# A change to a kernel

A Trainium2 kernel in Tile. Each change is traced through the code before it is run; then its result is given, and at the end why.

## The inputs

From the reference program:

~~~python
D_MODEL = 1024
BATCH = 1
SEQ = 256
DEPTH = 2
HEAD_DIM = 64
A_Q_HEADS = 8
A_KV_HEADS = 2
A_GROUP = A_Q_HEADS // A_KV_HEADS
WINDOW = 128
BLOCK = 128
ROPE_THETA = 500000.0
ROPE_DIM = HEAD_DIM // 4
A_WIDTH = A_Q_HEADS * HEAD_DIM
KV_WIDTH = A_KV_HEADS * HEAD_DIM
B_GROUPS = 8
B_GROUP_DIM = 64
B_WIDTH = B_GROUPS * B_GROUP_DIM
CHUNK = 128
EVEN_IN_WIDTH = A_WIDTH + 2 * KV_WIDTH + 2 * B_WIDTH
EVEN_MIX_WIDTH = A_WIDTH + B_WIDTH
POOL_WINDOWS = (2, 4, 8, 16)
POOL_GROUPS = len(POOL_WINDOWS)
POOL_WIDTH = D_MODEL
POOL_GROUP_DIM = POOL_WIDTH // POOL_GROUPS
MEM_LEN = 256
X_HEADS = 4
X_HEAD_DIM = D_MODEL // X_HEADS
N_EXPERTS = 16
N_EXPERT_GROUPS = 4
EXPERTS_PER_GROUP = N_EXPERTS // N_EXPERT_GROUPS
TOP_K = 2
D_EXPERT = D_MODEL // 2
ALPHA = (2.0 * DEPTH) ** 0.25
BETA = (8.0 * DEPTH) ** -0.25
LN_EPS = 1e-5
GRID_W = 64
CTX_LEN = 256
N_MIXERS = 3
Q_BLOCK = 128
ROPE_BASE = 10000.0
NORM_EPS = 1e-6
DIFF_DH = 64
DIFF_HEADS = D_MODEL // (2 * DIFF_DH)
def setup_inputs(seed=0):
    out = dict(first_inputs(seed))
    for name, value in second_inputs(seed + 1).items():
        if name != "x":
            out[name + "_2"] = value
    return out
def setup_inputs(seed=0):
    import zlib
    import numpy as np
    out = dict(_drawn_inputs(seed))
    spreads = {}
    factors = {'l0_sinks': 8.0,
     'l0_sgu_ln_b': 5.392,
     'ada_b_2': 3.25,
     'norm1_g_2': 8.0,
     'norm2_g_2': 6.848,
     'diff_q_norm_2': 8.0,
     'diff_k_norm_2': 8.0,
     'diff_lambda_q1_2': 64.0,
     'diff_lambda_k1_2': 64.0,
     'diff_lambda_q2_2': 8.0,
     'diff_lambda_k2_2': 8.0,
     'diff_subln_2': 8.0,
     'gqa_q_norm_2': 8.0,
     'gqa_k_norm_2': 8.0}
    for name, (base, spread) in spreads.items():
        noise = np.random.default_rng([zlib.crc32(name.encode()), seed]).standard_normal(out[name].shape)
        drawn = base * np.exp(spread * noise) if base else spread * noise
        out[name] = jnp.asarray(drawn.astype(out[name].dtype))
    for name, factor in factors.items():
        out[name] = (out[name] * factor).astype(out[name].dtype)
    return out
~~~

## The kernel

This version passes the check below. Parts that the changes do not touch are left out, as marked.

~~~python
import math
from contextlib import ExitStack
import numpy as np
import concourse.bass as bass
import concourse.tile as tile
from concourse import mybir
F32 = mybir.dt.float32
F32R = mybir.dt.float32r
I32 = mybir.dt.int32
AF = mybir.ActivationFunctionType
OP = mybir.AluOpType
AX = mybir.AxisListType.X
PSUM = bass.MemoryType.PSUM
# ... lines 14 to 26 left out
def _axial(n_tokens, head_dim):
# ... lines 28 to 30 left out
    half = head_dim // 2
    inv = np.float32(10000.0) ** (-np.arange(0, half, 2, dtype=np.float32) / np.float32(half))
# ... lines 33 to 36 left out
    sgn = np.concatenate([-np.ones(half // 2), np.ones(half // 2)] * 2)
# ... lines 38 to 80 left out
        for nh in range(2):
# ... lines 82 to 85 left out
def prepare(inputs):
# ... lines 87 to 107 left out
    for idx in range(5):
        l, i = divmod(idx, 3)
        for s, nm in enumerate("gb"):
            prm[:, P_LN + 16 * idx + 8 * s:P_LN + 16 * idx + 8 * s + 8] = _cols(f[f"l{l}_ln{i + 1}_{nm}"])
# ... lines 112 to 132 left out
        for nm in ("gate", "up"):
# ... lines 134 to 166 left out
def build(nc, tc, A, out):
    order = []
    for plan in (True, False):
        null = _Null()
        with ExitStack() as ctx:
            if plan:
                _build(null, null, null, null, ctx, order, True)
            else:
                ctx.enter_context(tc.manual_schedule())
                _build(nc, tc, A, out, ctx, order, False)
def _build(nc, tc, A, out, ctx, order, plan):
    V, S, T, G = nc.vector, nc.scalar, nc.tensor, nc.gpsimd
    pool = lambda n, **kw: ctx.enter_context(tc.tile_pool(name=n, bufs=1, **kw))
    cp, wp, bp, sp, dp = pool("cst"), pool("wts"), pool("big"), pool("sml"), pool("dram", space=bass.MemoryType.DRAM)
    pp = pool("ps", space=PSUM)
    def big(shape, dt, nm):
        return bp.tile(shape, dt, tag="big", name=nm, bufs=8)
    def q4(shape, dt, nm):
        return bp.tile(shape, dt, tag="q4", name=nm, bufs=7)
# ... lines 186 to 189 left out
    def sm(n, nm, dt=F32):
        return sp.tile([128, n], dt, tag="sm" if n <= 8 else "sm2", name=nm, bufs=24 if n <= 8 else 12)
    def mm(shape, nm="mm", tag="A"):
        return pp.tile(shape, F32, tag=tag, name=nm, bufs=3)
    def tp(shape, nm="tp", tag="tp"):
# ... lines 195 to 201 left out
        return wp.tile([128, 2048], F32, tag="raw", name="raw", bufs=3)
    def split(hi, lo, src, E=V, H=None):
        (H.tensor_copy if H else S.copy)(hi, src)
# ... lines 205 to 208 left out
            hi = wp.tile([128, 1024], F32R, tag="wh", name="wh", bufs=6)
# ... lines 210 to 213 left out
    class Stream:
        used, split, loaded, limit, lo, age, whole = 0, 0, 0, 2, (V, V), 0, 2
        spare = {"w": 0, "big": 0, "x": 0, "q": 0, "raw": 3}
        def room(self):
            n = dict(self.spare)
# ... lines 219 to 222 left out
            return next((k for k in n if n[k] > 0), None)
        def load(self, upto):
            while not plan and self.loaded < min(upto, len(order)):
# ... lines 226 to 228 left out
                name, j, _ = order[self.loaded]
                self.loaded += 1
                src = A[name][j]
                if kind in "xqw":
                    raw = [xt_("spare") if kind == "x" else q4([128, 1024], F32, "spare") if kind == "q" else
                           wp.tile([128, 1024], F32, tag=("wh", "wl")[h], name="spare", bufs=6) for h in range(2)]
                    for h in range(2):
                        nc.sync.dma_start(raw[h], src[:, 1024 * h:1024 * h + 1024])
                else:
                    raw = big([128, 2048], F32, "spare") if kind == "big" else rawt()
# ... lines 239 to 241 left out
        def fill(self, upto):
            while not plan and self.split < min(upto, len(order)):
                self.load(self.split + 1)
                r, kind, _ = self.raws.pop(0)
                whole = order[self.split][2]
                self.ready.append(r if whole else halves_of(r))
                if whole:
                    self.held.append(kind)
                self.split += 1
        def get(self, name, j, raw=False):
# ... lines 252 to 255 left out
            assert order[self.used] == (name, j, raw)
            self.fill(self.used + 1)
            self.used += 1
# ... lines 259 to 261 left out
        def ahead(self, n=2):
# ... lines 263 to 265 left out
            while not plan and self.split < len(order):
                ready = [o[2] for o in order[self.used:self.split]]
# ... lines 268 to 272 left out
                self.fill(self.split + 1)
            self.load(len(order))
    W = Stream()
    W.ready, W.raws, W.held = [], [], []
    def mm3(ps, sh, sl, mh, ml, start, stop_):
        T.matmul(ps, sh, mh, start=start, stop=False)
        T.matmul(ps, sh, ml, start=False, stop=False)
        T.matmul(ps, sl, mh, start=False, stop=stop_)
    def rsqrt(v, n, nm, V=V):
# ... lines 282 to 284 left out
        for _ in range(3):
# ... lines 286 to 291 left out
            if V is G:
# ... lines 293 to 297 left out
    def tm_half(pss, ts_, xh, xl, halves, k0, nk, width=512):
        per = 1024 // width
        for i, (hi, lo) in enumerate(halves):
            for t in ts_:
                for kk in range(per):
                    k = k0 + i * per + kk
                    c = slice(kk * width, (kk + 1) * width)
                    mm3(pss[t], xh(k, t), xl(k, t), hi[:, c], lo[:, c], k == 0, k == nk - 1)
    def tm_w(name, js, xh, xl, T_=2, tag="A", ahead=2, mid=None):
        pss = [mm([128, 512], f"{name}{t}", tag) for t in range(T_)]
        for i, j in enumerate(js):
# ... lines 309 to 312 left out
            tm_half(pss, range(T_), xh, xl, ws, 4 * i, 8)
        return pss
    def fm_chunk(name, j, xh, xl, nm):
        ps = mm([128, 2, 256], nm)
        ws = W.get(name, j)
        W.ahead()
        for h, (hi, lo) in enumerate(ws):
            for k in range(8):
                c = slice(k * 128, k * 128 + 128)
                T.matmul(ps[:, h], hi[:, c], xh[:, k], start=k == 0, stop=False)
                T.matmul(ps[:, h], hi[:, c], xl[:, k], start=False, stop=False)
                T.matmul(ps[:, h], lo[:, c], xh[:, k], start=False, stop=k == 7)
# ... lines 325 to 327 left out
    def ln_gb(idx, nm):
        gb = big([128, 2, 1024], F32, nm + "gb")
        G.dma_start(gb, A["lngb"][idx].to_broadcast([128, 2048]).rearrange("p (a b) -> p a b", a=2))
# ... lines 331 to 362 left out
    def add_ln(idx, x_old, wname, xh, xl, nm, before, between, after, mid=None):
        gb = ln_gb(idx, nm)
        tt = big([128, 2, 1024], F32, nm + "tt")
        st = [sm(16, nm + "st") for _ in range(2)]
        pss, hs = ln_first(tt, st, x_old, wname, xh, xl, mid)
        for t in range(2):
            tm_half(pss, (t,), xh, xl, hs, 0, 8)
# ... lines 370 to 380 left out
    def ln_acc(tt, st, x_old, t, nh, ps, mid=None):
# ... lines 382 to 386 left out
    def ln_first(tt, st, x_old, wname, xh, xl, mid=None):
        pss = tm_w(wname, (0, 1), xh, xl, mid=mid)
        for t in range(2):
            ln_acc(tt, st, x_old, t, 0, pss[t])
        pss = [mm([128, 512], f"{wname}n{t}", "B") for t in range(2)]
# ... lines 392 to 394 left out
    def add_ln_router(l, x_old, wname, xh, xl, nm):
        gb = ln_gb(3 * l + 1, nm)
        tt = big([128, 2, 1024], F32, nm + "tt")
        st = [sm(16, nm + "st") for _ in range(2)]
        pss, hs = ln_first(tt, st, x_old, wname, xh, xl)
# ... lines 400 to 416 left out
        def unit(t):
# ... lines 418 to 420 left out
            S.copy(zh[:, t], tt[:, t])
# ... lines 422 to 427 left out
        S.activation(gb, gb, AF.Copy, scale=ALPHA)
        tm_half(pss, (0,), xh, xl, hs[:2], 0, 8)
        turn(0, 0)
        turned(0, 0)
        tm_half(pss, (0,), xh, xl, hs[2:], 4, 8)
        ln_acc(tt, st, x_old, 0, 1, pss[0])
        stats.append(ln_moments(nm, st[0]))
        tm_half(pss, (1,), xh, xl, hs[:2], 0, 8)
        turn(1, 0)
        turned(1, 0)
        tm_half(pss, (1,), xh, xl, hs[2:3], 4, 8)
# ... lines 439 to 441 left out
        low(0, G)
        tm_half(pss, (1,), xh, xl, hs[3:], 6, 8)
# ... lines 444 to 461 left out
    lists = [dp.tile([8, 128, 8], F32, name=f"lists{l}") for l in range(2)]
    gscr = [[dp.tile([16, 128], F32, name=f"gscr{l}{i}") for i in range(2)] for l in range(2)]
    ada_rows = []
    def ada_half(l, j, r, tag):
# ... lines 466 to 468 left out
        ps = ada_rows[0]
# ... lines 470 to 476 left out
        S.copy(row, ps)
# ... lines 478 to 491 left out
    def ada_gain(l, half):
        a = ada[l][:, 3 * half + 1]
        g = prm[:, (P_N1, P_N2)[half] + 8 * l:(P_N1, P_N2)[half] + 8 * l + 8]
        for c in range(2):
            V.scalar_tensor_tensor(a[:, c], a[:, c], 1.0, g, op0=OP.add, op1=OP.mult)
    def ada_gate(l, half, tag):
        p = mm([128, 128], "gT", tag)
        T.transpose(p[:16], ada[l][:, 3 * half + 2].rearrange("p x k -> p (x k)"), ident)
        gr = s2([128, 128], F32, "gr")
        V.tensor_copy(gr[:16], p[:16])
        G.dma_start(gscr[l][half], gr[:16])
    def gate_row(l, i, c):
        g = q4([128, 1024], F32, "gate") if i == 0 else big([128, 2, 1024], F32, "gate")[:, 0]
        src = gscr[l][i][8 * c:8 * c + 8].rearrange("k p -> (k p)")[None, :]
        G.dma_start(g, src.to_broadcast([128, 1024]))
# ... lines 507 to 509 left out
    def ada_go(n=1, tag="A"):
        for _ in range(n):
            ada_step()
            if ada_todo:
                ada_half(*ada_todo.pop(0), tag)
                W.load(len(order))
# ... lines 516 to 523 left out
        raw = W.get("memT", 0, True)
# ... lines 525 to 528 left out
    xh, xl = big([128, 8, 256], F32R, "xTh"), big([128, 8, 256], F32R, "xTl")
# ... lines 530 to 533 left out
    else:
        W.used = W.split = W.loaded = 1
        rx, rwk = rawt(), rawt()
        wkv = [(wp.tile([128, 1024], F32R, tag="wh", name="wh", bufs=6),
                wp.tile([128, 1024], F32R, tag="wl", name="wl", bufs=6)) for _ in range(2)]
        rxv = rx.rearrange("p (k c) -> p k c", k=8)
        for q in range(4):
            c = slice(512 * q, 512 * q + 512)
            nc.sync.dma_start(rx[:, c], A["xT"][:, c])
            nc.sync.dma_start(rwk[:, c], A["w_in0"][0][:, c])
        for q in range(4):
            d, c = (slice(None), slice(2 * q, 2 * q + 2)), slice(512 * (q % 2), 512 * (q % 2) + 512)
            split(xh[d], xl[d], rxv[d])
# ... lines 547 to 549 left out
    tm_half(pkv, (0, 1), fmt(xh), fmt(xl), wkv, 0, 8, 256)
    W.load(2)
    nc.sync.dma_start(posi, A["pos"])
    nc.sync.dma_start(cst, A["cst"])
# ... lines 554 to 567 left out
    V.tensor_tensor(rc, rc, ang, op=OP.max)
# ... lines 569 to 573 left out
    for t in range(2):
        V0v = V0[:, t].rearrange("p (h d e) -> p h d e", h=2, d=2)
        vsrc = pkv[t][:, 128:].rearrange("p (h e) -> p h e", h=2)
        for d in range(2):
            S.copy(V0v[:, :, d], vsrc)
        qk = q4([128, 12, 64], F32, "qk")
        V.tensor_copy(qk[:, 8:10], pkv[t][:, :128].rearrange("p (h e) -> p h e", h=2))
        qks.append(qk)
    pq = tm_w("w_in0", (1, 2), fmt(xh), fmt(xl))
    msk = q4([128, 1024], F32, "msk")[:, :M_N]
    nc.sync.dma_start(msk, A["msk"])
    nc.sync.dma_start(prm, A["prm"])
    nc.sync.dma_start(rows, A["rows"][:, :R_LAM].to_broadcast([128, R_LAM]))
    kds = []
    for t in range(2):
        qk = qks[t]
        S.copy(qk[:, :8].rearrange("p h e -> p (h e)"), pq[t])
# ... lines 591 to 602 left out
    ug = q4([128, 2, 8, 64], F32, "ug")
    pbu = tm_w("w_in0", (3, 4), fmt(xh), fmt(xl))
    wg = q4([128, 8, 128], F32, "wg")
    nc.sync.dma_start(wg, A["sguwT"].rearrange("p (g t) -> p g t", g=8))
    rw = s2([128, 128], F32, "rwraw")
    nc.sync.dma_start(rw, A["router"])
    qkT = big([128, 6, 256], F32, "qkT")
    for t in range(2):
        for half in range(2):
            n = 4 if half == 0 else 2
            p = tp([128, 4, 128])
            for i in range(n):
                src = qks[t][:, 2 * i:2 * i + 2].rearrange("p h e -> p (h e)") if half == 0 else \
                    kds[t][:, i].rearrange("p d e -> p (d e)")
                T.transpose(p[:, i], src, ident)
            S.copy(qkT[:, 4 * half:4 * half + n, t * 128:(t + 1) * 128], p[:, :n])
# ... lines 619 to 638 left out
        V.tensor_tensor(m, m, sink, op=OP.max)
# ... lines 640 to 651 left out
    W.limit = 0
    vt = q4([128, 2, 8, 64], F32, "vt")
    trio = cp.tile([128, 2, 128], F32R, name="trio")
    S.copy(trio, msk[:, M_TRI:M_TRI + 256].rearrange("p (a b) -> p a b", a=2))
    rwhl, rwgb, raff = [], [], []
    for l in range(2):
        hl, gb = cp.tile([128, 8, 32], F32R, name=f"rwhl{l}"), s2([128, 8, 32], F32, "rwgb")
        for i in range(2):
            c = P_LN + 16 * (3 * l + 1) + 8 * i
            G.tensor_tensor(gb[:, :, 16 * i:16 * i + 16], rw.rearrange("p (k e) -> p k e", k=8),
                            prm[:, c:c + 8][:, :, None].to_broadcast([128, 8, 16]), op=OP.mult)
        split(hl[:, :, :16], hl[:, :, 16:], gb[:, :, :16], G, G)
# ... lines 664 to 675 left out
    pbv = tm_w("w_in0", (5, 6), fmt(xh), fmt(xl))
    W.limit = 2
    memh, meml = load_mem(V, V)
    W.ahead(1)
    normed(0)
    for t in range(2):
        S.activation(vt[:, t].rearrange("p g c -> p (g c)"), pbv[t], AF.Gelu_apprx_tanh)
    normed(1)
    def mem_k(l, j, kT):
        ps = fm_chunk(f"xk{l}", j, memh, meml, "memk")
        S.copy(kT[:, 2 * j:2 * j + 2], ps)
    def mem_v(l, nh, vm):
        pss = [mm([128, 512], f"memv{t}") for t in range(2)]
        for i in range(2):
            ws = W.get(f"xv{l}", 2 * nh + i)
            W.ahead()
# ... lines 692 to 703 stand in the diff
    vg = q4([128, 8, 2, 64], F32, "vg")
    units = [(0, 0, 0), (0, 1, 0), (1, 0, 0), (1, 0, 1), (1, 1, 0), (1, 1, 1)]
    PTs, po0 = {}, {}
    def turn0(u):
        t, kh, kc = units[u]
        p = tp([128, 4, 128])
        for i in range(4):
            T.transpose(p[:, i], Scs[t][:, kh * 4 + i, kc * 128:(kc + 1) * 128], ident)
        PTs[u] = s2([128, 4, 128], F32, "PT0")
        S.copy(PTs[u], p)
    def values0(u):
# ... lines 715 to 724 left out
    def gate_norm():
# ... lines 726 to 729 left out
        V.tensor_reduce(mu, vf, axis=AX, op=OP.add)
        V.tensor_scalar_mul(mu, mu, 1.0 / 64)
        V.tensor_tensor(vf, vf, bc(mu), op=OP.subtract)
        sq = q4([128, 16, 64], F32, "sq")
        S.activation(sq, vf, AF.Square)
        yield
        V.tensor_reduce(var, sq, axis=AX, op=OP.add)
        V.tensor_scalar(var, var, 1.0 / 64, LN_EPS, op0=OP.mult, op1=OP.add)
        r = rsqrt(var, 16, "sgr")
        V.tensor_tensor(vf, vf, bc(r), op=OP.mult)
        yield
        V.tensor_tensor(vt, vt, gb(0), op=OP.mult)
        V.tensor_tensor(vg.rearrange("p g t c -> p t g c"), vt, gb(1), op=OP.add)
        yield
    gn = gate_norm()
    mem_k(0, 0, kT)
# ... lines 746 to 748 left out
    next(gn)
    sg_gb = q4([128, 2, 512], F32, "sggb")
    nc.sync.dma_start(sg_gb, A["sguln"].to_broadcast([128, 1024]).rearrange("p (a b) -> p a b", a=2))
    mem_k(0, 1, kT)
# ... lines 753 to 756 left out
    next(gn)
    x = [xt_(f"x{t}") for t in range(2)]
    for t in range(2):
        nc.sync.dma_start(x[t], A["x"][t])
    mem_k(0, 2, kT)
# ... lines 762 to 765 left out
    next(gn)
    mem_k(0, 3, kT)
    values0(4)
    values0(5)
    pmx = [mm([128, 4, 2, 64], "pmx", "B") for _ in range(2)]
# ... lines 771 to 790 left out
    def cross(l, x, xh, xl, kT, vm, mid):
        qT = big([128, 8, 256], F32, "xqT")
        for j in range(4):
            ps = fm_chunk(f"xq{l}", j, xh, xl, "xq")
            S.copy(qT[:, 2 * j:2 * j + 2], ps)
            if j % 2:
                ada_go()
        PT = big([128, 2, 4, 256], F32, "xPT")
        Ps = {}
        for t in range(2):
            ts_ = slice(t * 128, t * 128 + 128)
            mx, sums = sm(4, "xmx"), sm(4, "xsum")
            for hp in range(2):
                ps = mm([128, 2, 256], "xs", "B")
                for i in range(2):
                    for kc in range(2):
                        T.matmul(ps[:, i], qT[:, 4 * hp + 2 * i + kc, ts_], kT[:, 4 * hp + 2 * i + kc],
# ... lines 808 to 810 left out
                P = Ps[t, hp] = s2([128, 2, 256], F32, "xP")
# ... lines 812 to 818 left out
        for _ in mid:
            pass
        for t in range(2):
            ts_ = slice(t * 128, t * 128 + 128)
            for hp in range(2):
                p = tp([128, 2, 2, 128])
                for mc in range(2):
                    for i in range(2):
                        T.transpose(p[:, mc, i], Ps[t, hp][:, i, mc * 128:mc * 128 + 128], ident)
                for mc in range(2):
                    (S.copy if mc else V.tensor_copy)(PT[:, mc, 2 * hp:2 * hp + 2, ts_], p[:, mc])
        W.ahead()
        oh, ol = big([128, 8, 256], F32R, "xoh"), big([128, 8, 256], F32R, "xol")
        for h in range(4):
            ps = mm([128, 2, 256], "xo", "B")
# ... lines 834 to 840 stand in the diff
        kf, r, p, sc = (sm(n, "ex" + c) for c in "krps")
        V.tensor_scalar(kf, d, 1.44269504088896341, 12582912.0, op0=OP.mult, op1=OP.add)
        V.tensor_scalar_add(kf, kf, -12582912.0)
        V.scalar_tensor_tensor(r, kf, -0.693359375, d, op0=OP.mult, op1=OP.add)
        V.scalar_tensor_tensor(r, kf, 2.12194440e-4, r, op0=OP.mult, op1=OP.add)
        V.tensor_scalar_mul(p, r, 1.9875691500e-4)
        for c in (1.3981999507e-3, 8.3334519073e-3, 4.1665795894e-2, 1.6666665459e-1, 5.0000001201e-1, 1.0):
            V.scalar_tensor_tensor(p, p, c, r, op0=OP.add, op1=OP.mult)
        V.tensor_scalar(sc.bitcast(I32), kf, 127.0, 8388608.0, op0=OP.add, op1=OP.mult)
        V.scalar_tensor_tensor(e, p, 1.0, sc, op0=OP.add, op1=OP.mult)
    def gather(l, k, ps, zh, zl, P, dst):
# ... lines 852 to 856 left out
        S.activation(dst, ps, AF.Identity, scale=prm[:, c:c + 1], bias=prm[:, c + 8:c + 9])
    def route(l, x):
        tt, zh, zl, lg, low, affine = x
        W.spare.update(w=5, x=2, big=2)
        W.whole = 16
# ... lines 862 to 865 left out
        V.tensor_reduce(mx, r3(lg), axis=AX, op=OP.max)
        for t in range(2):
            V.tensor_scalar(r3(d)[:, t], r3(lg)[:, t], mx[:, t:t + 1], -87.0, op0=OP.subtract, op1=OP.max)
        ada_go(2)
        exp_exact(e, d, 32)
        den = sm(2, "rden")
        V.tensor_reduce(den, r3(e), axis=AX, op=OP.add)
        V.reciprocal(den, den)
        V.tensor_tensor(r3(sc), r3(e), b16(den), op=OP.mult)
        V.tensor_tensor(r3(bi), r3(sc), rows[:, None, R_BIAS:R_BIAS + 16].to_broadcast([128, 2, 16]), op=OP.add)
        ada_go(2)
# ... lines 877 to 880 left out
        V.tensor_tensor(gt, b_o, b_s, op=OP.is_gt)
        V.tensor_tensor(eq, b_o, b_s, op=OP.is_equal)
        V.tensor_tensor(eq, eq, tri4, op=OP.mult)
        V.tensor_tensor(gt, gt, eq, op=OP.add)
        rank, sel, bs, gs = sm(32, "rank"), sm(32, "sel"), sm(32, "bs"), sm(8, "gs")
        V.tensor_reduce(g4(rank), gt, axis=AX, op=OP.add)
        V.tensor_scalar(sel, rank, 2.0, None, op0=OP.is_lt)
        V.tensor_tensor(bs, bi, sel, op=OP.mult)
        V.tensor_reduce(gs, g4(bs), axis=AX, op=OP.add)
# ... lines 890 to 892 left out
        V.tensor_reduce(gm, gs2, axis=AX, op=OP.max)
# ... lines 894 to 896 left out
        V.tensor_reduce(gm, ge2, axis=AX, op=OP.max)
        V.tensor_tensor(gsel2, ge2, b4(gm), op=OP.is_equal)
        W.limit = 0
# ... lines 900 to 907 left out
        tot = mm([128, 16], "tot", "A")
# ... lines 909 to 912 left out
        V.tensor_reduce(ofi, tot, axis=AX, op=OP.max)
        V.tensor_scalar(ofint, ofi, SLOTS + 0.5, None, op0=OP.is_gt)
        pm = sm(32, "posm")
        V.scalar_tensor_tensor(pm, pos, 1.0, eself, op0=OP.add, op1=OP.mult)
        Pm = [q4([128, 2, 512], F32R, "Pm") for _ in range(2)]
# ... lines 918 to 925 left out
        V.tensor_tensor(comb, sc, eself, op=OP.mult)
        V.tensor_reduce(cd, r3(comb), axis=AX, op=OP.add)
        V.reciprocal(cd, cd)
        V.tensor_tensor(r3(comb), r3(comb), b16(cd), op=OP.mult)
        listed(1)
        xg = [[big([128, 4, 512], F32, "xg") for _ in range(2)], []]
        def gather_half(h, ks, tags="AB"):
            if not xg[h]:
                xg[h] += [big([128, 4, 512], F32, "xg") for _ in range(2)]
            for k in ks:
                gather(l, k, mm([128, 512], "gat", tags[k % 2]), zh, zl, Pm[h], xg[h][k // 4][:, k % 4])
        W.limit = 2
# ... lines 938 to 940 left out
    def hidden_T(hm):
# ... lines 942 to 945 left out
        S.copy(hT, p)
# ... lines 947 to 950 left out
        V.scalar_tensor_tensor(hm, pu, cgc, sg, op0=OP.mult, op1=OP.mult)
        return hm
    def out_split(po):
        oh, ol = q4([128, 1024], F32R, "oh"), q4([128, 1024], F32R, "ol")
        for nh in range(2):
# ... lines 956 to 958 left out
    def scatter(oh, ol, lhs, tt, t, tags=("tp", "B")):
        for nh in range(2):
# ... lines 961 to 965 left out
    def overflow(l, ofint, pm, comb, tt, zh, zl):
        if plan:
            return
        v0 = nc.values_load(ofint[:1, 0:1], min_val=0, max_val=1)
        with tc.If(v0 > 0):
            both, P2, PT2 = s2([128, 16, 4], F32, "both"), s2([128, 2, 128], F32R, "P2"), s2([128, 2, 128], F32R, "PT2")
            x2, h2 = big([128, 2, 1024], F32, "x2"), big([128, 3, 512], F32, "h2")
            o2 = [q4([128, 1024], F32R, "o2") for _ in range(2)]
            ps = [mm([128, 512], "pg"), mm([128, 512], "pu")] + [mm([128, 512], f"po{nh}", "B") for nh in range(2)]
            p = tp([128, 4, 128])
            ps_, px, cg2 = sm(2, "ps"), sm(8, "px"), sm(1, "cg2")
            for i, s in enumerate((pm, comb)):
# ... lines 978 to 984 stand in the diff
                               P2, PT2, x2, o2, h2, ps, p, ps_, cg2)
    def beyond(l, pair, half, px, first, tt, zh, zl, P2, PT2, x2, o2, h2, ps, p, ps_, cg2):
        V.tensor_scalar_add(ps_, px[:, :2], -float(first))
        for t in range(2):
            V.tensor_scalar(P2[:, t], iota, ps_[:, t:t + 1], None, op0=OP.is_equal)
        f2, w = x2[:, 0].rearrange("p (k n) -> p k n", k=8), x2[:, 1]
        for k in range(8):
            gather(l, k, ps[2 + k % 2][:, :128], zh, zl, P2, f2[:, k])
        for t in range(2):
            T.matmul(ps[2][:, :1], P2[:, t].bitcast(F32), px[:, 2 + t:3 + t], start=t == 0, stop=t == 1)
        V.tensor_copy(cg2, ps[2][:, :1])
        for t in range(2):
# ... lines 997 to 1003 stand in the diff
                chunk(nm, c)
                for kk in range(2):
                    k = 2 * c + kk
                    T.matmul(ps[i], f2[:, k], w[:, kk * 512:kk * 512 + 512], start=k == 0, stop=k == 7)
        sg, hm, hT = (h2[:, i] for i in range(3))
        S.activation(sg, ps[0], AF.Silu)
        V.scalar_tensor_tensor(hm, ps[1], cg2, sg, op0=OP.mult, op1=OP.mult)
        for i in range(4):
            T.transpose(p[:, i], hm[:, i * 128:(i + 1) * 128], ident)
        S.copy(hT.rearrange("p (k n) -> p k n", k=4), p)
        for k in range(4):
# ... lines 1015 to 1017 left out
        for nh in range(2):
# ... lines 1019 to 1026 left out
    def moe(l, x, hooks):
        xg, gather_half, Pm, comb, tt, affine, beyond_lists = route(l, x)
        PT = [None, None]
# ... lines 1030 to 1053 left out
        def back(p, t, *tags):
            scatter(*o[p], PT[p // 4][:, p % 4, t], tt, t, *tags)
# ... lines 1056 to 1060 left out
                             comb[:, 16 * t:16 * t + 16], start=t == 0, stop=t == 1)
            for s in range(2):
                V.tensor_copy(cg[64 * s:64 * s + 64, 4 * h:4 * h + 4],
                              pc[64 * s:64 * s + 64, 8 * h + s:8 * h + s + 55:18])
        def lists_T(h):
            PT[h] = q4([128, 4, 2, 128], F32R, "PmT")
            for t in range(2):
                ps = tp([128, 4, 128])
                for i in range(4):
                    T.transpose(ps[:, i], Pm[h][:, t, i * 128:i * 128 + 128].bitcast(F32), ident)
                S.copy(PT[h][:, :, t], ps)
# ... lines 1072 to 1082 stand in the diff
                gains(0)
            else:
                hT[p - 1] = hidden_T(hm.pop(p - 1))
            if p > 1:
# ... lines 1087 to 1092 stand in the diff
                affine(0)
            if p == 1:
                affine(1)
                lists_T(0)
            if p in (2, 3):
                gather_half(1, range(4 * p - 8, 4 * p - 4), "BB")
            if p == 3:
                gains(1)
                lists_T(1)
            if p > 1:
                back(p - 2, 1)
            if p == 4:
                beyond_lists()
            if p in hooks:
                hooks[p]()
            if p:
                o[p - 1] = down(p - 1, hT.pop(p - 1))
# ... lines 1110 to 1131 stand in the diff
        last(t)
        st = sm(16, "ln3_0st")
        for hf in range(2):
            ln_stats(tt, t, hf, st)
        ln_unit(tt, t, "ln3_0", st)
        next(mk, None)
    xh, xl = ln_dst("ln3_0")
    for t in range(2):
        ln_T(2, tt, t, (xh, xl))
        next(mk, None)
    x = [ln_rows(tt, t, gb, "ln3_0") for t in range(2)]
    W.spare.update(x=1, q=1)
    W.ahead()
    band = big([128, 2, 4, 256], F32R, "band")
    G.dma_start(band.rearrange("p a b c -> p (a b c)"), A["band"].bitcast(F32R))
    invc = q4([128, 4, 256], F32, "invc")
    G.dma_start(invc, A["invc"].rearrange("p (g t) -> p g t", g=4))
    hh, hl = big([128, 2, 1024], F32R, "h1h"), big([128, 2, 1024], F32R, "h1l")
    for nh in range(2):
        pss = tm_w("w_in1", (2 * nh, 2 * nh + 1), fmt(xh), fmt(xl), tag="AB"[nh])
# ... lines 1152 to 1154 left out
        ada_go()
# ... lines 1156 to 1161 left out
        ps = mm([128, 2, 256], "pool", "AB"[g % 2])
# ... lines 1163 to 1176 left out
    ada_go()
    wpool = W.get("poolw", 0)
    for g in range(4):
        hi, lo = wpool[g // 2]
        ps = mm([128, 2, 256], "mapd")
        for i in range(2):
            for kc in range(2):
                o = (g % 2) * 512 + kc * 256 + i * 128
                k = 2 * g + kc
                T.matmul(ps[:, i], hi[:, o:o + 128], ph[:, k], start=kc == 0, stop=False)
                T.matmul(ps[:, i], hi[:, o:o + 128], pl_[:, k], start=False, stop=False)
                T.matmul(ps[:, i], lo[:, o:o + 128], ph[:, k], start=False, stop=kc == 1)
        for i in range(2):
            k = 2 * g + i
            sc = prm[:, P_PS + k:P_PS + k + 1]
            S.activation(mh[:, k], ps[:, i], AF.Copy, scale=sc)
# ... lines 1193 to 1203 stand in the diff
        return [[big([128, 4, 512], F32R, nm + str(i)) for i in range(2)] for _ in range(2)]
    def lhs_of(hT):
        return tuple((lambda k, t, h=h: h[k // 4][:, k % 4, t * 128:(t + 1) * 128]) for h in hT)
    def square_sum(ss, t, hf=None):
        junk = s2([128, 512], F32, "junk")
        for h in ((0, 1) if hf is None else (hf,)):
            S.activation(junk, xs4[t][:, 512 * h:512 * h + 512], AF.Square, accum_out=ss[:, t, h:h + 1])
    def rms_r(ss, xc, nm, E=V):
        v = sm(2, nm + "v")
        V.tensor_reduce(v, ss[:, 2 * xc:2 * xc + 2], axis=AX, op=OP.add)
        E.tensor_scalar(v, v, 1.0 / 1024, RMS_EPS, op0=OP.mult, op1=OP.add)
        return rsqrt(v, 2, nm + "r", E)
    def rms_z(ss, xc, nm, E=V):
        r = rms_r(ss, xc, nm, E)
        z = []
        for t in range(2):
            zt = q4([128, 1024], F32, nm + "z")
# ... lines 1221 to 1223 left out
    def rms_T(*args):
        for _ in rms_steps(*args):
            pass
    def rms_steps(l, half, xc, hT, z):
        sA, sB = 3 * half + 1, 3 * half
        for kp in range(4):
# ... lines 1230 to 1242 left out
            yield
    def rms_tile(l, half, hT, ss, t):
        v, z = sm(1, "rtv"), q4([128, 1024], F32, "rtz")
# ... lines 1246 to 1248 left out
        yield
        a = ada[l][:, 3 * half:3 * half + 2, 0]
# ... lines 1251 to 1261 left out
        yield
    def rope_tables(name, dh, off, E=V):
        n = dh // 4
        raw = s2([128, 2, 2, dh], F32, "rtraw")
        G.dma_start(raw.rearrange("p a b c -> p (a b c)"), A[name])
        gains = s2([128, 2, dh], F32, "gains")
        G.dma_start(gains.rearrange("p a b -> p (a b)"), A["rows"][:, off:off + 2 * dh].to_broadcast([128, 2 * dh]))
        yield
        tabs = []
        both = q4([128, 2, 2, 2, 128], F32, "tb") if dh == 128 else None
# ... lines 1272 to 1281 left out
        yield tabs
    def rotate(qs, nt, nh, t0, dh, tb, E=V):
# ... lines 1284 to 1293 left out
    def residual(ps, t, nh, gate, ss=None, E=V):
# ... lines 1295 to 1303 left out
    def lambda_():
        lt, ls = s2([128, 2, 64], F32, "lt"), sm(2, "ls")
        lr = s2([128, 4, 64], F32, "lr4")
        G.dma_start(lr, A["rows"][:, R_LAM:R_LAM + 256].to_broadcast([128, 256]).rearrange("p (a b) -> p a b", b=64))
        V.tensor_tensor(lt, lr[:, 0:2], lr[:, 2:4], op=OP.mult)
        V.tensor_reduce(ls, lt, axis=AX, op=OP.add)
# ... lines 1310 to 1313 left out
    class Quarter:
        def __init__(self, qd):
            self.qd, self.w, self.ps, self.todo = qd, {}, {}, []
            self.T = [[q4([128, 2, 512], F32R, f"d{a}T")] for a in "qk"]
            if qd == 2:
                lo = [wp.tile([128, 1024], F32R, tag=t, name=t, bufs=6) for t in ("wh", "wl")]
# ... lines 1320 to 1324 left out
            self.v = q4([128, 4, 256], F32, "dv")
            self.rq, self.ss = sm(16, "drq"), {}
        def half(self, part, xc, t, last):
# ... lines 1328 to 1336 left out
            if last:
# ... lines 1338 to 1343 left out
        def end(self, part, xc, ps):
            if part == 2:
                S.copy(self.v[:, 2 * xc:2 * xc + 2], ps)
                return
            qs, sq = s2([128, 2, 4, 64], F32, "qs"), s2([128, 512], F32, "qsq")
            S.copy(qs.rearrange("p t h d -> p t (h d)"), ps)
# ... lines 1350 to 1354 left out
            G.tensor_scalar(ss, ss, 1.0 / 64, RMS_EPS, op0=OP.mult, op1=OP.add)
            r = rsqrt(ss, 8, "dr", G)
            if part == 0:
                G.tensor_scalar_mul(self.rq[:, 8 * xc:8 * xc + 8], r, 0.125)
# ... lines 1359 to 1365 left out
        def turn(self, age=0):
            self.scale(2 * age)
            while self.todo and self.todo[0][0] >= age * (1 + self.todo[0][1]):
                _, part, xc, qs, _ = self.todo.pop(0)
# ... lines 1370 to 1382 left out
    class Unit:
# ... lines 1384 to 1387 left out
        def scores(self):
# ... lines 1389 to 1392 left out
            pss = [mm([128, 512], "dsc", "B")[:, :n] for _ in range(2)]
# ... lines 1394 to 1401 left out
        def exps(self):
            n, (pss, mx, rq) = 128 * self.nk, self.pend
            self.P = []
            for m in range(2):
                P = s2([128, 512], F32, "dP")
# ... lines 1407 to 1418 left out
        def turn(self):
# ... lines 1420 to 1422 left out
            S.copy(self.P[1][:, :self.nk * 128], p[:, :self.nk].rearrange("p a b -> p (a b)"))
        def values(self):
# ... lines 1425 to 1432 left out
            if self.ti == 1:
                g = self.finish(self.po.pop(key), self.rs.pop(key))
                next(g)
                self.os.append(g)
        def finish(self, po, rs):
            b4 = lambda a: a[:, :, None].to_broadcast([128, 4, 128])
            os_, sq, ss = q4([128, 4, 128], F32, "os"), s2([128, 4, 128], F32, "osq"), sm(4, "oss")
            V.tensor_tensor(os_, po, b4(rs), op=OP.mult)
            S.activation(sq, os_, AF.Square)
            yield
            V.tensor_reduce(ss, sq, axis=AX, op=OP.add)
            G.tensor_scalar(ss, ss, 1.0 / 128, RMS_EPS, op0=OP.mult, op1=OP.add)
            r = rsqrt(ss, 4, "or", G)
            yield
            V.tensor_tensor(os_, os_, b4(r), op=OP.mult)
            yield
# ... lines 1449 to 1457 left out
    def out_step():
        for g in list(Unit.os):
            if next(g, 0) == 0:
                Unit.os.remove(g)
    def swiglu(l, xcs, hT, fills, end, hooks={}):
        nt = 2 * len(xcs)
        n = 128 * nt
        tiles = order4[-nt:]
        hid, pend = {}, []
        raws = iter(range(11))
        def next_half():
            if not pend:
                pend.extend(W.get(f"dn{l}", next(raws)))
# ... lines 1471 to 1478 left out
        def chunk(j, first=None):
# ... lines 1480 to 1494 left out
            hd = hid[j] = q4([128, 2, 512], F32R, "hid")
            split(hd[:, 0, :n], hd[:, 1, :n], sg[:, :n])
        def down_half(ps, t, j, half, i0, i1):
            hi, lo = half
# ... lines 1499 to 1509 left out
        for b, nk in enumerate(FFN_BLOCKS):
            for j in range(k0 + 1 + (b == 0), k0 + nk + (b < 3)):
                chunk(j)
                if l == 0 and j in (5, 11, 17):
                    ada_go(2, "B")
            if b < 3:
                for nh in range(2):
                    pss = {t: mm([128, 512], "fd", "B" if i < 3 else "A") for i, t in enumerate(tiles)}
# ... lines 1518 to 1525 left out
        hs = [[next_half() for _ in range(nk // 2)] for _ in range(2)]
        k0 -= nk
        last = [(0, 0), (1, 0), (0, 1), (1, 1)]
        if len(xcs) > 1:
            last = [(2, 0), (2, 1), (3, 0), (3, 1)] + last
        for n, (t, nh) in enumerate(last):
# ... lines 1532 to 1540 left out
    def context_rows():
        W.spare["x"] = 1
        lambda_()
        for t in range(2):
            xs4[2 + t] = xt_(f"c{t}")
            G.dma_start(xs4[2 + t], A["ctx"][t])
    def context_start():
        nonlocal hT, Lh, Ll, tabs
        ss = ss_tile("ssc")
        rope = rope_tables("ax64", 64, R_QN, G)
        square_sum(ss, 2)
        next(rope)
        yield
        square_sum(ss, 3)
        z = rms_z(ss, 1, "c0", G)
        yield
        tabs = next(rope)
        yield
# ... lines 1559 to 1562 left out
        W.lo = G, G
        gb5.append(ln_gb(5, "ln3_1"))
        yield
    tabs, gb5 = None, []
    cs = context_start()
    last, tt = moe(1, x, {1: context_rows, **{p: lambda: next(cs) for p in (4, 5, 6, 8)}})
    W.whole = 4
    mv, zx = sm(4, "ln3_1mv"), []
    for t in range(2):
        last(t, (("tp", "tp"), ("A", "A"))[t])
# ... lines 1573 to 1585 left out
    def context_group(part):
        for t in range(2):
            Qs[0].half(PARTS[part], 1, t, False)
        W.limit = 2 - part
# ... lines 1590 to 1592 left out
    for t in range(2):
        xs4[t] = xt_(f"y{t}")
        V.scalar_tensor_tensor(xs4[t], tt[:, t], r[:, t:t + 1], gb5[0][:, 1], op0=OP.mult, op1=OP.add)
        zx.append(q4([128, 1024], F32, "x0z"))
        S.activation(zx[t], xs4[t], AF.Square, accum_out=ss[:, t:t + 1])
# ... lines 1598 to 1603 left out
    ada_go(2)
    Qs[0].turn()
    ada_go(2)
    rms_T(0, 0, 0, hT, zx)
    W.spare["big"], W.age, W.lo, W.whole = 2, 2, (G, G), 2
    units = [Unit(Qs[0], h, t) for ts_ in ((2, 3), (0, 1)) for h in range(2) for t in ts_]
    def step(u, fills):
        fills = list(fills)
        def fill():
            if fills:
                fills.pop(0)()
# ... lines 1615 to 1617 left out
        if len(fills) > 1:
            fill()
# ... lines 1620 to 1628 left out
        fill()
# ... lines 1630 to 1632 left out
    def latent_half(part, t):
        Qs[0].half(PARTS[part], 0, t, t == 1)
# ... lines 1635 to 1638 left out
    for part in range(3):
        step(part, [lambda t=t: latent_half(part, t) for t in range(2)])
    step(3, [lambda: ada_go(2)])
    Qs[0].turn()
    def project(qd, part, xc, t):
# ... lines 1644 to 1648 left out
        Q.half(PARTS[part], xc, t, (xc, t) == (0, 1))
        if part == 1:
            W.spare["big"] = max(0, 2 - qd)
# ... lines 1652 to 1660 left out
        ps = mm([128, 512], "dout")
# ... lines 1662 to 1666 left out
    W.limit = 2
    for u in range(4, 27):
# ... lines 1669 to 1671 left out
        step(u, todo[:n])
        del todo[:n]
        if u in (10, 14):
            ada_go(2)
    gate = [gate_row(0, 0, c) for c in range(2)]
    todo = [lambda t=t, nh=nh: out_part(t, nh) for nh in range(2) for t in order4]
    for u in range(27, 33):
        step(u, [todo.pop(0)])
# ... lines 1680 to 1688 left out
    pss = {}
    for i, t in enumerate(order4):
        for nh, (hi, lo) in enumerate(hs):
# ... lines 1692 to 1701 left out
    ada_go(1, "B")
    next(cT)
    ada_go(1, "B")
    next(cT)
    for t in range(2):
        residual(pss[t, 0], t, 0, gate, None, G)
        next(cT)
        residual(pss[t, 1], t, 1, gate, None, G)
    for t in range(2):
        square_sum(ss, t)
    W.age, W.lo = 0, (V, V)
# ... lines 1713 to 1716 left out
    def before_last():
        ada_step()
        W.lo = V, G
        next(rope)
    def context_norm():
        ada_end()
        nonlocal zc
        zc = rms_z(ss, 1, "gc")
    def context_T():
        nonlocal cT, hT
        hT2 = hT_tiles("h1")
        cT = rms_steps(1, 0, 1, hT2, zc)
        next(cT)
        next(cT)
        hT = hT2
        W.ahead()
    swiglu(0, (0, 1), hT, lambda: rms_T(0, 1, 0, hT, zx),
           lambda ps, t, nh, g: residual(ps, t, nh, g, *((ss,) if t > 1 else (None, G))),
           {0: before_last, 4: context_norm, 6: context_T})
    for _ in cT:
# ... lines 1737 to 1741 left out
    kT = [q4([128, 2, 512], F32R, "gkT") for _ in range(2)]
    vv = q4([128, 4, 256], F32, "gv")
    qT = [big([128, 8, 256], F32R, "gqT") for _ in range(2)]
    hs = W.get("gkv", 0) + W.get("gkv", 1)
    W.limit = 1
    W.ahead()
    def norm_scale(ss_, n, nm):
        G.tensor_scalar(ss_, ss_, 1.0 / 128, RMS_EPS, op0=OP.mult, op1=OP.add)
        return rsqrt(ss_, n, nm, G)
    def heads_in(dst, ps, ss_, nh):
        sq = s2([128, 128], F32, "gsq")
        S.copy(dst.rearrange("p h d -> p (h d)"), ps)
# ... lines 1754 to 1756 left out
    def kv_tile(t, mid=None):
        xc = t // 2
        ps = mm([128, 512], "gkv", "B")
        tm_half({t: ps}, (t,), Lh, Ll, hs[:2], 0, 8)
        if mid:
            mid()
        tm_half({t: ps}, (t,), Lh, Ll, hs[2:], 4, 8)
        if t % 2 == 0:
            ks[xc], kss[xc] = s2([128, 2, 2, 128], F32, "gks"), sm(4, "gkss")
        heads_in(ks[xc][:, t % 2], ps[:, :256], kss[xc][:, 2 * (t % 2):2 * (t % 2) + 2], 2)
        S.copy(vv[:, t], ps[:, 256:])
        if t % 2:
            kr[xc] = norm_scale(kss[xc], 4, "gkr")
            if xc == 0:
                rotate(ks[xc], 2, 2, 0, 128, tabs[1])
    def k_turn(xc):
# ... lines 1773 to 1779 left out
        hi, lo = (d[:, :, 256 * xc:256 * xc + 256] for d in kT)
        if xc:
            g = prm[:, P_GKG:P_GKG + 1]
            S.activation(hi, p, AF.Copy, scale=g)
            V.scalar_tensor_tensor(lo, p, g, hi.bitcast(F32), op0=OP.mult, op1=OP.subtract)
        else:
            split(hi, lo, p)
    kv_tile(2)
    xT = rms_steps(1, 0, 0, hT, zx)
    kv_tile(3, lambda: (next(xT), next(xT)))
    for _ in xT:
        pass
# ... lines 1792 to 1799 stand in the diff
    def q_half(g, i, t):
        if t == 0:
            hs[:] = W.get("gq", 2 * g + i)
            W.ahead()
        if i == 0:
            pq[t, g] = mm([128, 512], "gq", "BA"[g])
        tm_half({t: pq[t, g]}, (t,), Lh, Ll, hs, 4 * i, 8)
    def q_heads(g, t):
        if t == 0:
            qss[g] = sm(8, "gqss")
        q = qs[t, g] = s2([128, 1, 4, 128], F32, "gqs")
        heads_in(q[:, 0], pq.pop((t, g)), qss[g][:, 4 * t:4 * t + 4], 4)
        rotate(q, 1, 4, t, 128, tabs[0], (V, G)[g])
        if t:
            r = norm_scale(qss[g], 8, "gqr")
            rq[g] = sm(8, "grq")
            G.tensor_scalar_mul(rq[g], r, 128 ** -0.5)
    def q_turn(g, t):
        p, q = tp([128, 4, 128]), qs.pop((t, g))
        for h in range(4):
            T.transpose(p[:, h], q[:, 0, h], ident)
        split(*(d[:, 4 * g:4 * g + 4, t * 128:(t + 1) * 128] for d in qT), p)
    for i in range(2):
        for t in range(2):
# ... lines 1824 to 1833 stand in the diff
    def g_scores(u):
        kv, t, hq = u // 8, u // 4 % 2, u % 4
        ps = mm([128, 512], "gsc", "B")
        mm3(ps, *(d[:, 4 * kv + hq, t * 128:(t + 1) * 128] for d in qT), *(d[:, kv] for d in kT), True, True)
        m, s = sm(1, "gmx"), sm(1, "gsum")
        r = rq[kv][:, 4 * t + hq:4 * t + hq + 1]
        V.tensor_reduce(m, ps, axis=AX, op=OP.max)
        V.scalar_tensor_tensor(m, m, -1.0, r, op0=OP.mult, op1=OP.mult)
        P = s2([128, 512], F32, "gP")
        S.activation(P, ps, AF.Exp, bias=m, scale=r, accum_out=s)
        Pg[u] = P, s
# ... lines 1845 to 1848 left out
    def g_turn(u):
# ... lines 1850 to 1852 left out
        P, _ = Pg.pop(u)
# ... lines 1854 to 1856 left out
        (S.copy if hq % 2 else V.tensor_copy)(PTs[u // 4][:, :, hq], p)
    def g_values(b):
# ... lines 1859 to 1862 left out
        if not os_:
            os_.extend(big([128, 8, 256], F32R, "go") for _ in range(2))
        split(*(d[:, 4 * kv:4 * kv + 4, t * 128:t * 128 + 128] for d in os_), po)
    for i in range(21):
# ... lines 1867 to 1872 left out
        if i < 2:
            q_half(1, 1, i)
# ... lines 1875 to 1880 left out
        if i in (3, 7, 11, 15):
            ada_go(2)
# ... lines 1883 to 1887 left out
    W.spare["big"], W.whole = 2, 4
    ss = ss_tile("ss3")
    pss = [mm([128, 512], "gout") for _ in range(2)]
# ... lines 1891 to 1893 left out
        W.limit = 2
# ... lines 1895 to 1900 left out
    for t in range(2):
        ps = mm([128, 512], "gout", "B")
        tm_half({t: ps}, (t,), *map(fmt, os_), hs, 0, 8)
        residual(ps, t, 1, gate, ss)
        next(rT[t])
    for t in range(2):
        ada_go(2)
        next(rT[t])
    W.lo = V, V
    W.spare["big"] = 0
# ... lines 1911 to 1915 left out
def kernel(**inputs):
# ... lines 1917 to 1920 left out
    A = {n: nc.dram_tensor(n, a.shape, mybir.dt.from_np(a.dtype), kind="ExternalInput").ap()
         for n, a in arrays.items()}
    out = nc.dram_tensor("out_0_dram", (2, 128, 1024), F32, kind="ExternalOutput").ap()
    with tile.TileContext(nc) as tc:
        build(nc, tc, A, out)
    r = _run(nc, [arrays], core_ids=[0])
    return r.results[0]["out_0_dram"].reshape(1, 256, 1024)
~~~

## The check

Each version is built for the chip and then run in the instruction-level simulator with its race detector on. The run must end, and the outputs must be finite and agree with the reference within bounds. A version can fail by a data race, a semaphore race, a deadlock, NaN or inf, wrong values, a read of memory that it has not written, or a refusal by the build. The simulator fills memory that was never written with NaN and refuses most reads of bytes that still belong to an earlier tile. Tile gives a tile its slot at its first write; tiles of one tag take their slots in the order in which the code first writes them, while other ready work may be reordered; a deadlock over slots is found when the kernel is built. The race detector takes semaphore waits and drains, with what follows from them, as order. Queue order serves between TensorE's matmuls and transposes, except in the row-tile case below; on another engine it does not order a compute instruction's write after an earlier compute instruction's read, whatever the distance. It also counts as data races, when nothing orders them, two engines on one PSUM bank and 32-partition quadrant, reads included; two matmuls from different row tiles of one tiling mode into one bank and quadrant; and two Pool instructions in which different Q7 cores both read or both write the same 16 partitions, the cores being counted from each operand's start partition. A wait on an engine's compute instruction covers its earlier compute instructions. Most reads of SBUF or PSUM bytes last written under another tensor's name are refused, padding included.

## Change 1, to the kernel above

~~~diff
--- before.py
+++ after.py
@@ -692,12 +692,12 @@
             tm_half(pss, range(2), fmt(memh), fmt(meml), ws, 4 * i, 8)
             if i == 1:
                 for t in range(2):
-                    S.copy(vm[:, t, nh * 512:nh * 512 + 512], pss[t])
+                    S.copy(vm[t][:, nh * 512:nh * 512 + 512], pss[t])
             yield
     def idle():
         pass
     def mem_v_steps(l, vm):
-        step = mem_v(l, 0, vm)
+        step = mem_v(l, l, vm)
         return (lambda: next(step)), idle, (lambda: next(step))
     kT = big([128, 8, 256], F32, "memK")
     mh, ml = big([128, 8, 256], F32R, "mixh"), big([128, 8, 256], F32R, "mixl")
@@ -834,7 +834,7 @@
             for i in range(2):
                 j = 2 * h + i
                 for mc in range(2):
-                    T.matmul(ps[:, i], vm[:, mc, j * 128:j * 128 + 128], PT[:, mc, h], start=mc == 0, stop=mc == 1)
+                    T.matmul(ps[:, i], vm[mc][:, j * 128:j * 128 + 128], PT[:, mc, h], start=mc == 0, stop=mc == 1)
             split(oh[:, 2 * h:2 * h + 2], ol[:, 2 * h:2 * h + 2], ps)
         return add_ln_router(l, x, f"xo{l}", fmt(oh), fmt(ol), f"ln2_{l}")
     def exp_exact(e, d, n):
@@ -978,7 +978,7 @@
                 V.tensor_copy(both[:, :, 2 * i:2 * i + 2], s.rearrange("p (t e) -> p e t", t=2))
             G.dma_start(lists[l].rearrange("a p c -> p a c"), both.rearrange("p (a s) c -> p a (s c)", s=2))
             with tc.For_i(0, 8, 1) as pair:
-                nc.sync.dma_start(px, lists[l][bass.ds(pair, 1)].rearrange("a p c -> (a p) c"))
+                G.dma_start(px, lists[l][bass.ds(pair, 1)].rearrange("a p c -> (a p) c"))
                 for s in range(2):
                     for r in range(2):
                         beyond(l, pair, s, px[:, 4 * s:4 * s + 4], SLOTS + 128 * r, tt, zh, zl,
@@ -997,7 +997,7 @@
             T.transpose(p[:, t], P2[:, t].bitcast(F32), ident)
         S.copy(PT2, p[:, :2])
         def chunk(nm, c):
-            nc.sync.dma_start(w, A[f"{nm}{l}"][bass.ds(pair, 1), c, :, 1024 * half:1024 * half + 1024]
+            G.dma_start(w, A[f"{nm}{l}"][bass.ds(pair, 1), c, :, 1024 * half:1024 * half + 1024]
                               .rearrange("a p n -> (a p) n"))
         for i, nm in enumerate(("gate", "up")):
             for c in range(4):
@@ -1072,11 +1072,15 @@
         for p in range(9):
             if p == 1:
                 W.spare["big"] = 1
+            if p == 4 and l == 0:
+                W.spare["w"], W.lo = 3, (V, V)
             if p == 5:
-                W.spare["big"] = 3
+                W.spare["big"] = 1 if l == 0 else 3
             if p == 8:
                 W.spare.update(w=0, big=0, x=1 - l, q=1 - l)
                 W.lo = V, G
+                if l == 0:
+                    W.fill(W.used + 1)
             if p < 8:
                 pg = first(p, "gate")
             if p == 0:
@@ -1087,6 +1091,8 @@
                 back(p - 2, 0)
             if p < 8:
                 pu = first(p, "up")
+                if l == 0 and p > 4:
+                    W.fill(W.used + 1)
                 hm[p] = gated(pg, pu, cg[:, p:p + 1])
             if p == 0:
                 ada_end()
@@ -1110,22 +1116,30 @@
         W.ahead()
         return lambda t, *tags: back(7, t, *tags), tt
     vm = big([128, 2, 1024], F32, "memV")
+    vm = vm[:, 0], vm[:, 1]
     x, xh, xl = add_ln(0, x, "w_out0", fmt(mh), fmt(ml), "ln1_0", *mem_v_steps(0, vm), mid=gate_T)
     W.spare.update(x=1, q=1)
     W.whole, W.lo = 4, (V, G)
     x = cross(0, x, xh, xl, kT, vm, mem_v(0, 1, vm))
     def late_mem():
-        nonlocal memh, meml, kT
+        nonlocal memh, meml, kT, vm
         memh, meml = load_mem(G)
         yield
         kT = big([128, 8, 256], F32, "memK")
         for j in range(4):
+            yield
             mem_k(1, j, kT)
-            if j % 2:
-                ada_go()
+        yield
+        vm = [q4([128, 1024], F32, "memV") for _ in range(2)]
+        step = mem_v(1, 0, vm)
+        next(step)
+        yield
+        next(step)
+        for _ in range(3):
+            ada_go()
             yield
     mk = late_mem()
-    last, tt = moe(0, x, {8: lambda: next(mk)})
+    last, tt = moe(0, x, {p: lambda: next(mk) for p in range(4, 9)})
     W.whole = 4
     gb = ln_gb(2, "ln3_0")
     for t in range(2):
@@ -1193,11 +1207,14 @@
             V.scalar_tensor_tensor(ml[:, k], ps[:, i], sc, mh[:, k].bitcast(F32), op0=OP.mult, op1=OP.subtract)
     ada_go()
     W.ahead()
-    vm = big([128, 2, 1024], F32, "memV")
     W.spare["x"] = 0
     x, xh, xl = add_ln(3, x, "w_out1", fmt(mh), fmt(ml), "ln1_1", *mem_v_steps(1, vm))
     W.spare.update(x=1, q=1)
-    x = cross(1, x, xh, xl, kT, vm, mem_v(1, 1, vm))
+    def ada_fill():
+        for _ in range(2):
+            ada_go(2)
+            yield
+    x = cross(1, x, xh, xl, kT, vm, ada_fill())
     xs4 = [None] * 4
     order4 = (2, 3, 0, 1)
     def hT_tiles(nm):
@@ -1792,8 +1809,8 @@
     tabs = next(rope)
     gate = [gate_row(1, 0, 0)]
     kv_tile(0)
+    kv_tile(1)
     k_turn(1)
-    kv_tile(1)
     W.limit = 2
     W.ahead()
     qs, qss, rq, pq = {}, {}, {}, {}
@@ -1824,10 +1841,10 @@
             q_half(0, i, t)
             if i:
                 q_heads(0, t)
-        if i == 0:
+    for t in range(2):
+        q_half(1, 0, t)
+        if t == 0:
             k_turn(0)
-    for t in range(2):
-        q_half(1, 0, t)
         q_turn(0, t)
     os_ = []
     Pg, PTs = {}, {}
~~~

### Trace

1. Hunks in order:
   - `mem_v` copies into `vm[t][:, ...]`; `mem_v_steps` runs half `nh = l`.
   - `cross` reads `vm[mc][:, ...]`.
   - The overflow loop's `px` and `w` loads move from `nc.sync` to `G`.
   - `moe` with l=0: `spare["w"]=3`, `lo=(V,V)` at p=4; `spare["big"]=1` at p=5; extra `W.fill(W.used + 1)` after `up` for p=5..7 and at p=8.
   - Layer 0 `vm` becomes two slices of one `big` tile. `late_mem` is spread over p=4..8, and makes layer 1's `vm` as two `q4` tiles of 4 KiB.
   - The old `big` "memV" of layer 1 goes; `cross(1)` gets `ada_fill()` as its `mid`.
   - `kv_tile(1)` moves before `k_turn(1)`; `k_turn(0)` moves after `q_half(1, 0, 0)`.

2. Is every half of `vm` written before `cross` reads it? Layer 0: `mem_v_steps(0, vm)` runs `mem_v(0, 0, vm)`, columns 0:512; `mem_v(0, 1, vm)` as `mid` writes 512:1024. `for _ in mid: pass` ends it before the `vm[mc]` matmuls. Layer 1: `late_mem` runs `mem_v(1, 0, vm)`, and `mem_v_steps(1, vm)` runs `mem_v(1, 1, vm)`. In each, the copies for t=0 and 1 come at i=1, that is, on the second `next`. All four blocks of both layers are covered, provided both `next(step)` calls of `late_mem` happen.

3. Counting those calls. The hooks give five: p=4 `load_mem`; p=5 allocates `kT` and stops at the yield before j=0; p=6 `mem_k(1, 0)`; p=7 j=1; p=8 j=2. The two rounds after `last(t)` give the sixth, j=3, and the seventh, `vm` and the first `next(step)`. The two rounds after `ln_T` give the eighth, the second `next(step)` with one `ada_go`, and the ninth, another `ada_go`. The third `ada_go` is never reached. The old generator also ran two (j=1 and 3), and `ada_fill` adds four. The count is not short, and `vm` is fully written before `add_ln(3)`.

4. Which `vm` does `add_ln(3)` receive? `nonlocal memh, meml, kT, vm` rebinds the outer name at the seventh call. `mem_v_steps(1, vm)` is evaluated later, so it sees the `q4` pair. `kT` is likewise rebound at p=5, after `cross(0)` read the old one. Names are consistent.

5. Does the weight order still match? `order` comes from the plan pass through the same code, and `get` asserts `order[self.used] == (name, j, raw)`. `fill` and `load` are guarded by `not plan`; the new `W.fill` calls neither move `used` nor depend on plan data other than `order`. The order closes.

6. Can the early `fill` hang over `wh`/`wl` slots (6 each)? A split item needs two pairs for its halves, while expert weights are whole and are kept as raws. In `route`, `spare` has w=5, which would leave one pair. The change lowers it to 3 at p=4. The first split item is `xk1` at hook 6. At p=5 the new fill only meets `down` of expert pair 4, which is whole. At p=6, after `up`, the next item is `xk1` 0, and two pairs are needed beside three spare ones: 5 of 6. The loads made under w=5 are consumed by gate, up and down of p=4 and 5, before that fill. The room count itself is in left-out lines; the printed counts fit.

7. `big` slots (8) at p=4 and 5. At p=1..3: `tt`, `zh`, `zl`, four `xg`, one spare: 8. At p=4, `beyond_lists()` precedes `hooks[4]`, and `xg[0]` has served expert pairs 0..3. `zh`, `zl` are last read by the overflow there. Afterwards: `tt`, two `xg`, `memh`, `meml` if these are `big`, `kT`, one spare: 7. That is why the spare is 1 rather than 3. Overflow's `x2` and `h2` come before `memh`, with `xg[0]`'s two slots free. It holds.

8. `q4` slots (7) around p=8. `PT[1]`, two `o[6]`, two `o[7]`, and a q spare of two: 7. `vm` is first written on the eighth call, by the copies after the second `next(step)`; both `last(t)` scatters were issued earlier, so `PT[1]` and `o[7]` are free. Later: `vm` 2, spare 2, `invc` 1: 5 of 7. The pooling lines that might take more are left out. In `cross(1)` the last reads of `vm` precede the two `Pm` of `route`.

9. PSUM tag "A" (3): `mem_v` holds two tiles from call seven to call eight. Only the first `ln_T` stands between, whose body is left out; its transposes would naturally use `tp`. In call eight the copies precede `ada_go`, so a row in "A" finds a slot. In `cross(1)`, `ada_fill` replaces two held `mem_v` tiles with `ada_go`, which is lighter. No bank is held by a later-written release here.

10. Overflow DMAs on `G`. Is Pool legal for them? They are plain copies; `px` and `w` are F32 SBUF slices, 128 partitions with rows of 32 bytes or 4 KiB, and the Trainium skill allows plain copies from GpSimd as SWDGE. The loop reads `lists[l]`, which `G.dma_start(lists[l]...)` wrote. Two DMAs on one queue are not ordered by the queue, as the Trainium skill warns, but Tile tracks the DRAM tile and puts a wait there. `w` is reloaded after the matmuls that read it; the WAR dependence is tracked the same way. Few descriptors are needed, 128 rows per load. It closes.

11. Moved `k_turn`. `kv_tile(1)` writes `ks[0]`, `kr[0]` and rotates `ks[0]`; `k_turn(1)` reads `ks[1]`, `kr[1]`, finished by `kv_tile(3)`. They are disjoint. `k_turn(0)` writes the columns 0:256 of `kT`, before any `g_scores`. Between, `ks[0]` stays live while `q_heads(0, 0)` and `(0, 1)` take two `qs`, a `gsq` and rotation temporaries from `s2`. The number of `s2` buffers is left out; it must already hold several 512-float tiles such as `dP`. PSUM: `pq[t, 0]` use "B" and are copied by `q_heads`; `pq[t, 1]` use two of three "A". `k_turn`'s tile is consumed within the call.

12. Weighing. No certain fault was met. The riskiest new access is layer 1's `vm` in `q4`, written by `S.copy(vm[t][...])`, and it is closed by step 3's call count and by `last(t)` preceding it. What remains is slot pressure in unseen lines (`s2`, pooling `q4`, `room`), which would show as a deadlock. The forecast is a pass.

Verdict before the run: it passes the check (chance of passing: 69 in 100).

### Result

The version passed the check. It also gave the right result on a Trainium2 chip.

## Why change 1 passed

A near version deadlocked:

~~~text
DeadlockException: Deadlock detected!
Tile ada_4329 (needed by I-4330, InstMatmult from kernel.py::471) is waiting for a slot of tag 'A' of pool 'ps' (bufs=3); all of that tag's slots are held by adat_4320, w_in10_4246, w_in11_4247.
Tile h1l_4245 (needed by I-4317, InstTensorTensor from kernel.py::205) is waiting for a slot of tag 'big' of pool 'big' (bufs=8); all of that tag's slots are held by band_4240, h1h_4244, ln3_0h_4133, ln3_0l_4134, memK_3444, memTh_3307, memTl_3308, memV_4096.
[cut]
~~~

From that version to this one:

~~~diff
--- before.py
+++ after.py
@@ -693,5 +693,5 @@
             if i == 1:
                 for t in range(2):
-                    S.copy(vm[:, t, nh * 512:nh * 512 + 512], pss[t])
+                    S.copy(vm[t][:, nh * 512:nh * 512 + 512], pss[t])
             yield
     def idle():
@@ -835,5 +835,5 @@
                 j = 2 * h + i
                 for mc in range(2):
-                    T.matmul(ps[:, i], vm[:, mc, j * 128:j * 128 + 128], PT[:, mc, h], start=mc == 0, stop=mc == 1)
+                    T.matmul(ps[:, i], vm[mc][:, j * 128:j * 128 + 128], PT[:, mc, h], start=mc == 0, stop=mc == 1)
             split(oh[:, 2 * h:2 * h + 2], ol[:, 2 * h:2 * h + 2], ps)
         return add_ln_router(l, x, f"xo{l}", fmt(oh), fmt(ol), f"ln2_{l}")
@@ -1080,4 +1080,6 @@
                 W.spare.update(w=0, big=0, x=1 - l, q=1 - l)
                 W.lo = V, G
+                if l == 0:
+                    W.fill(W.used + 1)
             if p < 8:
                 pg = first(p, "gate")
@@ -1090,4 +1092,6 @@
             if p < 8:
                 pu = first(p, "up")
+                if l == 0 and p > 4:
+                    W.fill(W.used + 1)
                 hm[p] = gated(pg, pu, cg[:, p:p + 1])
             if p == 0:
@@ -1113,4 +1117,5 @@
         return lambda t, *tags: back(7, t, *tags), tt
     vm = big([128, 2, 1024], F32, "memV")
+    vm = vm[:, 0], vm[:, 1]
     x, xh, xl = add_ln(0, x, "w_out0", fmt(mh), fmt(ml), "ln1_0", *mem_v_steps(0, vm), mid=gate_T)
     W.spare.update(x=1, q=1)
@@ -1126,5 +1131,5 @@
             mem_k(1, j, kT)
         yield
-        vm = big([128, 2, 1024], F32, "memV")
+        vm = [q4([128, 1024], F32, "memV") for _ in range(2)]
         step = mem_v(1, 0, vm)
         next(step)
~~~

The tight place is the `big` tag (8 slots) in layer 1's pooling, at `hh, hl = big(...), big(...)`. `memh` and `meml` are still live there, because `mem_v(1, 1, vm)` reads them later, in `add_ln(3)`; `kT` waits for `cross(1)`.

The near version also made layer 1's `vm` a `big` tile, first written in `late_mem`. The message lists eight holders: `band_4240`, `h1h_4244`, `ln3_0h_4133`, `ln3_0l_4134`, `memK_3444`, `memTh_3307`, `memTl_3308`, `memV_4096`. `h1l_4245` is the ninth and waits at I-4317. The tag `A` wait likely follows from it: `w_in10_4246` and `w_in11_4247` stay held while the split out of them cannot finish.

The passing line is `vm = [q4([128, 1024], F32, "memV") for _ in range(2)]`. Without `memV`, the seven remaining holders and `h1l` make exactly 8. The indexing `vm[t]` and `vm[mc]`, with `vm = vm[:, 0], vm[:, 1]` for layer 0, lets both layouts share one code path.

The kernel before the change was protected by creating its `memV` after pooling, just before `add_ln(3)`. The rule, that a tile waits at its first write while all slots of its tag are held, comes from the check's statement and the message.

The trace in hindsight. The forecast was right, but the trace never counted the deciding place. Steps 2 to 4 settle the data flow, except that step 3 is false in "`vm` is fully written before `add_ln(3)`": `late_mem` runs `mem_v(1, 0, vm)`, which writes columns 0:512 only, and columns 512:1024 are written inside `add_ln(3)` by `mem_v(1, 1, vm)`, as step 2 says. Both halves are still written before `cross(1)` reads them. Step 7 counts `big` only around p=1 to 5, not at `hh, hl`, where `band`, two `ln3_0` tiles, two `memT` tiles, `memK`, `h1h` and `h1l` fill all 8 slots. Step 8 names the move to `q4` without saying what it saves.

Step 7 is false in "At p=1..3: `tt`, `zh`, `zl`, four `xg`": by the printed calls, `gather_half(1, ...)` runs at p=2 and 3, so two `xg` are written at p=1, three after p=2, four after p=3.

Steps 6, 8, 9 and 11 leaned on left-out lines (`room`, pooling, `ln_T`, the `s2` count). The result settles their doubts over slots for this build.

To carry over. When a tile's first write moves earlier, count its tag's slots at every later point up to its last read, including the longer-lived tiles it depends on, and not only where it is now created.
